# A change to a kernel

A Trainium2 kernel in raw Bass. Each change is traced through the code before it is run; then its result is given, and at the end why.

## The inputs

From the reference program:

~~~python
D_MODEL = 1024
BATCH = 1
SEQ = 512
DEPTH = 1
DEC_BATCH = 8
DEC_SEQ = 8
PAST_LEN = 1024
PAGE_SIZE = 128
HEAD_DIM = 64
MIX_WIDTH = D_MODEL
GROUP_WIDTH = MIX_WIDTH // 4
N_GROUP_HEADS = GROUP_WIDTH // HEAD_DIM
H_RWKV = N_GROUP_HEADS
H_FOX = N_GROUP_HEADS
H_MOBA = N_GROUP_HEADS
H_SB = N_GROUP_HEADS
H_ATT = H_FOX + H_MOBA + H_SB
RWKV_DECAY_RANK = 64
RWKV_A_RANK = 64
RWKV_GATE_RANK = 128
N_RWKV_COLS = 3 * GROUP_WIDTH + RWKV_DECAY_RANK + RWKV_A_RANK + RWKV_GATE_RANK
N_IN = N_RWKV_COLS + 3 * H_ATT * HEAD_DIM + H_FOX
D_FF = 4 * D_MODEL
MOBA_BLOCK = 256
MOBA_TOPK = 3
Q_BLOCK = 128
MOBA_Q_BLOCK = 64
RMS_EPS = 1e-6
RWKV_GN_EPS = 64e-5
RWKV_DECAY_OFFSET = 0.5
FORGET_BIAS = 3.0
POOL_NUM = 5
POOL_DEN = 4
kernel_name = 'hybrid_rwkv7_fox_moba_stickbreaking_step'
~~~

The reference program's inputs, by name, type and shape:

~~~text
x_prompt: float32 [1, 512, 1024]
x_sample: float32 [8, 8, 1024]
cache_kv: float32 [1, 80, 128, 2, 12, 64]
cache_logf: float32 [1, 80, 128, 4]
state_wkv: float32 [1, 8, 4, 64, 64]
state_shift: float32 [1, 8, 1024]
page_table: int32 [8, 8]
attn_norm: float32 [1, 1024]
w_in: float32 [1, 1024, 3332]
rwkv_mu: float32 [1, 1024]
rwkv_w0: float32 [1, 256]
rwkv_w_up: float32 [1, 64, 256]
rwkv_a0: float32 [1, 256]
rwkv_a_up: float32 [1, 64, 256]
rwkv_g_up: float32 [1, 128, 256]
rwkv_k_k: float32 [1, 256]
rwkv_k_a: float32 [1, 256]
rwkv_r_k: float32 [1, 4, 64]
rwkv_gn_w: float32 [1, 256]
rwkv_gn_b: float32 [1, 256]
q_norm: float32 [1, 8, 64]
k_norm: float32 [1, 8, 64]
b_forget: float32 [1, 4]
w_out: float32 [1, 1024, 1024]
mlp_norm: float32 [1, 1024]
w_mlp_up: float32 [1, 1024, 4096]
w_mlp_down: float32 [1, 4096, 1024]
~~~

## The kernel

This version passes the check below. Parts that the changes do not touch are left out, as marked.

~~~python
from contextlib import ExitStack
import numpy as np
import concourse.bass as bass
from concourse import mybir
F32 = mybir.dt.float32
I32 = mybir.dt.int32
F32R = mybir.dt.float32r
ALU = mybir.AluOpType
ACT = mybir.ActivationFunctionType
AX = mybir.AxisListType
D = 1024
SEQ, DB, DT = 512, 8, 8
NS = DB * DT
T = SEQ + NS
# ... lines 15 to 38 left out
K_ID, K_ONE, K_CAU, K_STR, K_ID64 = 0, 128, 256, 384, 512
K_IOTA = 576
N_CST = 580
# ... lines 42 to 49 left out
def constants():
    p = np.arange(128)
    cst = np.zeros((128, N_CST), np.float32)
    cst[:, K_ID:K_ID + 128] = np.eye(128)
    cst[:, K_ONE:K_ONE + 128] = (p[:, None] // 64 == p[None, :] // 64)
    cst[:, K_CAU:K_CAU + 128] = np.where(p[None, :] <= p[:, None], 0, NEG)
    cst[:, K_STR:K_STR + 128] = np.where(p[None, :] < p[:, None], 0, NEG)
    q = p % 64
    t = np.arange(64)
    cst[:, K_ID64:K_ID64 + 64] = (q[:, None] == t[None, :])
# ... lines 60 to 86 left out
    cst[:, K_IOTA:K_IOTA + 4] = np.arange(1, 5)
    return cst, rc, sc, pcst
def build(nc, d, o):
    ctx = ExitStack()
    with ctx:
# ... lines 92 to 95 left out
        cst = sb("cst", [128, N_CST])
# ... lines 97 to 108 left out
        with ExitStack() as before:
            W, HM, QK, AR = (before.enter_context(nc.sbuf_tensor(n, shape, F32)) for n, shape in (
# ... lines 111 to 123 left out
        U = sb("U", [128, 16, T], F32R)
# ... lines 125 to 127 left out
        PS = ctx.enter_context(nc.psum_tensor("PS", [128, 8 * 512], F32))
        ident = cst[:, K_ID:K_ID + 128]
        ones_head = cst[:, K_ONE:K_ONE + 128]
# ... lines 131 to 145 left out
        xin = ARf[:, 2 * D:7 * D].rearrange("p (t c) -> p t c", t=5)
# ... lines 147 to 152 left out
        xs = ARf[:, 16 * T:16 * T + 5 * D].rearrange("p (t c) -> p t c", t=5)
# ... lines 154 to 160 left out
        rstd = small[:, 5:10]
# ... lines 162 to 238 left out
        in_const = sem("in_const")
        in_cst = sem("in_cst")
# ... lines 241 to 258 left out
        xs_ready = sem("xs_ready")
# ... lines 260 to 537 left out
        AFTER = {n: [("L", L_AT.index(n))] for n in L_AT}
        ORDER = []
        for n in range(A_FROM):
            ORDER += [("R", n)] + AFTER.get(n, [])
        PLAN = """
            As0 R23 R24 R25 Ap0 Ay0 As1 R26 R27 Ap1 R28 R29 Ay1 As2 R30 R31 R32 R33 R34 R35 R36 R37 R38 Ap2 Ay2 R39
            R40 As3 R41 R42 Ap3 R43 R44 Ay3 R45 R46 As4 R47 R48 Ap4 R49 Ay4 As5 R50 R51 R52 R53 R54 R55 R56 R57 Ap5
            R58 R59 R60 R61 R62 R63 R64 Ay5 As6 R65 Ap6 Ay6 As7 B0 R66 Ap7 R67 R68 B1 Ay7 R69 R70 As8 R71 R72 Ap8
            Ay8 As9 R73 R74 G0 G1 Ap9 G2 K0 G3 K1 G4 Ay9 K2 As10 K3 Ap10 Ay10 K4 As11 K5 Ap11 K6 Ay11 K7 As12 K8
            Ap12 K9 K10 K11 Ay12 K12 K13 As13 K14 Ap13 K15 Ay13 As14 K16 K17 K18 Ap14 K19 Ay14 K20 K21 K22 As15 K23
            K24 N0 S0 Ap15 Ay15 P0 M0 As16 K25 Ap16 K26 Q0 K27 Ay16 X0 K28 X1 K29 As17 K30 Ap17 Ay17 K31 As18 X2 K32
            K33 Ap18 K34 Ay18 K35 K36 As19 V0 K37 K38 V1 Ap19 K39 Ay19 K40 As20 K41 V2 V3 Ap20 Ay20 K42 As21 V4 K43
            Ap21 K44 V5 Ay21 K45 K46 As22 V6 K47 N1 Ap22 V7 Ay22 S1 As23 V8 Ap23 V9 Ay23 P1 As24 Ap24 F0 O0 T0 M1 X3
            Ay24 As25 Q1 Ap25 O1 X4 X5 Ay25 O2 V10 O3 V11 V12 V13 V14 V15 V16 V17 V18 V19 F1 T1
        """
        KINDS = [t.rstrip("0123456789") for t in PLAN.split()]
        ORDER += [(kind, int(t[len(kind):])) for kind, t in zip(KINDS, PLAN.split())]
        TURNED_EARLY = [next(i for what, i in ORDER[ORDER.index(("N", n)):] if what == "Ap") for n in range(NB_G)]
        PAGES = [(ORDER.index(("K", 3 * s)), "K", s) for s in range(NB_G * NPG)]
        PAGES += [(ORDER.index(("V", g * (NJ + 1) + p + 1)), "V", g * NPG + p) for g in range(NB_G) for p in range(NPG)]
        PAGES = [(kind, s) for at, kind, s in sorted(PAGES)]
        SPARE = {("V", NPG + 4): 4, ("V", NPG + 5): 5, ("V", NPG + 6): 6}
        RING = [x for x in PAGES if x not in SPARE]
        def page_slot(kind, s):
            return SPARE[kind, s] if (kind, s) in SPARE else RING.index((kind, s)) % 4
        def page_home(kind, s):
            return ring4[page_slot(kind, s)]
        def page_wait(eng, kind, s):
            at = page_slot(kind, s)
            same = [x for x in PAGES[:PAGES.index((kind, s)) + 1] if page_slot(*x) == at]
            eng.wait_ge(in_page[at], 64 * len(same))
        def load_pages(eng, kind, s):
            at = page_slot(kind, s)
            g, p = divmod(s, NPG)
            homes = [page_at(eng, (NG_B * g + bb) * NPG + p) for bb in range(NG_B)]
            if at == 4:
                eng.wait_ge(spt_ps, NJ)
            elif at > 4:
                eng.wait_ge(s_ps, NU)
                eng.wait_ge(zn_ps, 2)
            elif RING.index((kind, s)) >= 4:
                was, before = RING[RING.index((kind, s)) - 4]
                if was == "K":
                    eng.wait_ge(kt_ps, 6 * (before + 1))
                else:
                    eng.wait_ge(spv_ps, NJ * (before // NPG) + before % NPG + 1)
            for bb in range(NG_B):
                src = d["cache_kv"][0, homes[bb], :, int(kind == "V"), :, :]
                eng.dma_start(ring4[at][:, bb, :], src.rearrange("n t h c -> (n t) (h c)")).then_inc(in_page[at], 64 // NG_B)
        def load_forgets(eng, first, landed):
            for n in range(first, DB * NPG, 2):
                b, p = divmod(n, NPG)
                eng.dma_start(Call[4 * b:4 * b + 4, p * PAGE:(p + 1) * PAGE],
                              d["logf_t"][page_at(eng, n), :, :].rearrange("n h t -> (n h) t")).then_inc(landed, 16)
        def unit_of(u):
            s, x = divmod(u, 3)
            g, p = divmod(s, NPG)
            return s, g, p, x
        block = ctx.enter_context(nc.Block())
        @block.sync
        def _(sp):
# ... lines 599 to 605 stand in the diff
                    sp.wait_ge(*piece_used(i - 2))
                c0, cols = P_COLS[i]
                sp.dma_start(piece_raw(i), w_in[:, :, c0:c0 + cols]).then_inc(in_w[i % 2], 16)
            def load_mlp(q):
                if q >= 4 and quad_of(q - 2) is not None:
                    sp.wait_ge(s_lo, N_T + 4 * quad_of(q - 2) + 3)
                elif q >= 4:
                    sp.wait_ge(w_hi, split_at(q - 2))
                    sp.wait_ge(w_lo, split_at(q - 2))
                    r, i = divmod(q - 2, 8)
                    if i >= 4:
                        n, g = divmod(i - 4, 2)
                        sp.wait_ge(*((y_ps, 10 * r + 5 * n + 1) if g else (dn_used, 4 * r + 2 * n + 1)))
                landed = in_up[q] if q < 2 else in_raw[q % 2]
                sp.dma_start(mlp_place(Wraw, q), mlp[q]).then_inc(landed, 16)
            for n in range(3):
# ... lines 622 to 627 stand in the diff
            sp.wait_ge(xT_ps, 5)
            sp.dma_start(lora[:, 0:256], d["lora_wa"]).then_inc(in_lora, 16)
            sp.dma_start(lora[:, 256:512], d["rwkv_g_up"][0]).then_inc(in_lora, 16)
            sp.dma_start(knorm, d["k_norm"].rearrange("l h d -> l (h d)").to_broadcast([128, 512])).then_inc(in_kn, 16)
            for i in range(2, 9):
                load_piece(i)
            sp.wait_ge(qkv_ps, 30)
            sp.dma_start(rc[:, RC_KEPT:], d["rc"][:, RC_KEPT:]).then_inc(in_rc, 16)
            sp.dma_start(Wf[:, prompt_c:prompt_c + N_PC], d["pcst"]).then_inc(in_pc, 16)
            sp.dma_start(X4[:, 0:1024], d["s0"]).then_inc(in_s0, 16)
            sp.wait_ge(cT_ready, 1)
            sp.dma_start(sums_out, cT).then_inc(cT_out, 16)
# ... lines 640 to 646 stand in the diff
            sp.wait_ge(masked_ready, 2)
            sp.dma_start(rc[:, 0:N_SC], d["sc"]).then_inc(in_sc, 16)
            sp.wait_ge(c_ps, AT["Y", 1] + 1)
            load_pages(sp, *PAGES[2])
            sp.wait_ge(c_ps, AT["SS", 1] + 1)
            load_pages(sp, "K", 1)
            sp.wait_ge(rw_done, 1)
            for kind, s in PAGES[3:-1]:
                load_pages(sp, kind, s)
            sp.wait_ge(pv_ps, NU)
            sp.dma_start(four(out_raw[1]), w_out_piece(1)).then_inc(in_wo[1], 16)
            load_pages(sp, *PAGES[-1])
            sp.wait_ge(spt_ps, NB_G * NJ)
            for i in range(2, 4):
                sp.dma_start(four(out_raw[i]), w_out_piece(i)).then_inc(in_wo[i], 16)
            sp.wait_ge(stored, 16 * 12)
            sp.wait_ge(yt_ps, NB_G)
            for t in OUT_TILES:
                sp.dma_start(x2[0:TILES[t][1], t, :], xrows(t)).then_inc(in_resid, 16)
            for q in range(2):
                load_mlp(q)
            sp.wait_ge(o_ps, 10)
            for q in range(2, NM):
                load_mlp(q)
            for i, (t0, nr) in enumerate(TILES):
                sp.wait_ge(y_ready, 10 * NR - 4 + i)
                sp.dma_start(orows("y", i, 0, D), x2[0:nr, i, :]).then_inc(y_stored, 16)
            sp.wait_ge(y_stored, 16 * 5)
            sp.wait_ge(stored, 16 * (5 + 5 + 2))
            sp.wait_ge(k_out, 16 * 5)
            sp.wait_ge(k_out1, 16 * 5)
            sp.wait_ge(shift_out, 16 * 2)
        @block.gpsimd
        def _(pool):
            pool.wait_ge(shift_ev, 1)
            pool.dma_start(o["shift_prompt"], shift_sb[0:1, :]).then_inc(shift_out, 16)
            pool.dma_start(o["shift_sample"], shift_sb[1:9, :]).then_inc(shift_out, 16)
            for g in (2, 3):
                pool.wait_ge(qk_normed, 5 * (g + 1))
                for i, (t0, nr) in enumerate(TILES):
# ... lines 687 to 693 stand in the diff
                pool.dma_start(orows("kv", i, AW, 2 * AW).rearrange("n (h c) -> n h c", h=2),
                               ring[0:nr, :, i, :]).then_inc(stored, 16)
            pool.wait_ge(logf_ready, 1)
            for i, (t0, nr) in enumerate(TILES):
                pool.dma_start(orows("logf", i, 0, 4), logf[0:nr, 4 * i:4 * i + 4]).then_inc(stored, 16)
            pool.wait_ge(rw_done, 1)
            pool.dma_start(o["wkv_prompt"], X4[:, 3648:3776]).then_inc(stored, 16)
            pool.dma_start(o["wkv_sample"], X4[:, 0:1024]).then_inc(stored, 16)
            pool.wait_ge(zn_ps, 2)
            pool.wait_ge(zn_ev, 2)
            pool.dma_start(four(out_raw[0]), w_out_piece(0)).then_inc(in_wo[0], 16)
        @block.tensor
        def _(pe):
            mm, turn = nc.tensor.matmul, nc.tensor.transpose
            pe.wait_ge(in_cst, 16)
            def turn_row(i):
                t0, nr = TILES[i]
                pe.wait_ge(xs_ready, i + 1)
                if i >= 2:
# ... lines 713 to 720 stand in the diff
            def mm3(out, lhs, rhs, start, stop, skip=False):
                (lH, lL), (rH, rL) = lhs, rhs
                mm(out, lH, rH, start=start, stop=False, skip_group_check=skip)
                mm(out, lH, rL, start=False, stop=False, skip_group_check=skip)
                return mm(out, lL, rH, start=False, stop=stop, skip_group_check=skip)
            def normed(k, t):
                return HR[:, k, t], hL[k // 6][:, k % 6, t]
            def tile(g, t):
                n, i = N_AT[g, t], g + 3
                t0, nr = TILES[t]
                if n >= 4:
                    pe.wait_ge(qkv_ev, n - 3)
                if n == 2:
                    pe.wait_ge(p_ready, 8)
                bank = (n % 4) * 512
                if t == 4:
                    piece_wait(pe, i)
                elif t == 0:
                    pe.wait_ge(g_hi, 3 + i)
                    pe.wait_ge(g_lo, 3 + i)
                for k in range(KT):
                    if t < 4:
                        last = mm3(PS[:, bank:bank + QW[g]], normed(k, slice(t0, t0 + nr)),
                                   (piece_hi(i)[:, k, :], piece_lo(i)[:, k, :]), k == 0, k == KT - 1)
                        continue
                    for rows, c0, c1 in ((slice(0, NS), 0, QH), (slice(64, 64 + NS), QH, QW[g])):
                        last = mm(PS[rows, bank:bank + c1 - c0], hs[k // 6][:, k % 6, :], piece_raw(i)[:, k, c0:c1],
                                  start=(k == 0), stop=(k == KT - 1), skip_group_check=True)
                last.then_inc(qkv_ps, 1)
            def mixed_half(m, a):
                i, c = m // 3, slice((m % 3) * 128, (m % 3 + 1) * 128)
                if m < 3 or m % 3 == 0:
                    pe.wait_ge(g_hi, m + 1 if m < 3 else 3 + i)
                    pe.wait_ge(g_lo, m + 1 if m < 3 else 3 + i)
                if m >= 3:
                    pe.wait_ge(p_ready, m - 2)
                out = pair((m + 1) % 3 + 1)
                for k in range(KT):
                    last = mm3(out[:, a, :], (piece_hi(i)[:, k, c], piece_lo(i)[:, k, c]),
                               normed(k, slice(a * 288, (a + 1) * 288)), k == 0, k == KT - 1)
                return last
            pe.wait_ge(hT_ready, 3)
            mixed_half(0, 0)
            turn_row(4)
            mixed_half(1, 0)
            pe.wait_ge(hT_ready, 5)
            mixed_half(0, 1).then_inc(p_ps, 1)
            mixed_half(1, 1).then_inc(p_ps, 1)
            for m in range(2, 8):
                if m == 7:
                    tile(0, 4)
                mixed_half(m, 0)
                mixed_half(m, 1).then_inc(p_ps, 1)
            def turn_qk(g, tiles):
                for t in tiles:
                    t0, nr = TILES[t]
                    r = g * 5 + t
                    pe.wait_ge(qk_normed, r + 1)
                    if r >= 4:
                        pe.wait_ge(tr_ev, r - 3)
                    base = (4 + r % 4) * 512
                    for j in range(3):
                        last = turn(PS[:, base + j * 128:base + j * 128 + nr],
                                    ring[0:nr, g % 2, t, j * 128:(j + 1) * 128], ident[0:nr, 0:nr])
                    last.then_inc(tr_ps, 1)
            def head_sums(j0, slot_n):
                for a in range(2):
                    j = j0 + a
                    if j >= 2:
                        pe.wait_ge(hs_ev, j - 1)
                    src = slot(slot_n)[:, a, :]
                    for hf in range(2):
                        last = mm(pair(2 + j % 2)[:, hf, :], ones_head, src[:, hf * 288:(hf + 1) * 288], start=True, stop=True)
                    last.then_inc(hs_ps, 1)
            def lora_products(a):
                if a == 0:
                    pe.wait_ge(lact, 2)
                    pe.wait_ge(in_lora, 32)
                    pe.wait_ge(shift_ev, 1)
                else:
                    pe.wait_ge(lora_ev, 2 * a)
                for hf in range(2):
                    cols = slice(hf * 288, (hf + 1) * 288)
                    if a == 2:
                        for j in range(2):
                            last = mm(pair(2 + j)[:, hf, :], lora[:, 256 + j * 128:256 + (j + 1) * 128], xm[:, 7, cols],
                                      start=True, stop=True)
                        continue
                    for i, rows in enumerate((slice(0, 64), slice(64, 128))):
                        last = mm(pair(2 + i)[:, hf, :], lora[rows, a * 128:(a + 1) * 128], xm[rows, 6, cols],
                                  start=True, stop=True)
                last.then_inc(lora_ps, 1)
            tile(0, 0)
            pe.wait_ge(p_ready, 8)
            for m in range(8):
                last = turn(PS[0:9, 2048 + m * 128:2048 + (m + 1) * 128], pT[:, m, SEQ - 1:T:DT], ident)
            last.then_inc(shift_ps, 1)
            tile(0, 1)
            tile(1, 4)
            for a, x in enumerate(((0, 2), (0, 3), (1, 0))):
                lora_products(a)
                tile(*x)
            tile(1, 1)
            pe.wait_ge(lora_ev, 6)
            turn_qk(0, range(4))
            tile(1, 2)
            turn_qk(0, [4])
            tile(2, 4)
            tile(1, 3)
# ... lines 830 to 835 stand in the diff
            head_sums(2, 13)
            tile(2, 2)
            pe.wait_ge(hs_ev, 4)
            turn_qk(1, range(4))
            tile(3, 4)
            turn_qk(1, [4])
            tile(2, 3)
            for g in (3, 4):
                for t in range(3):
                    tile(g, t)
                turn_qk(g - 1, range(4))
                tile(g + 1, 4)
                turn_qk(g - 1, [4])
                tile(g, 3)
            for t in range(4):
                tile(5, t)
            pe.wait_ge(ops_ready, 1)
            pe.wait_ge(qkv_ev, 30)
            def begin(kind, a, *after):
                n = AT[kind, a]
                need = max([AT[x, a] + 1 for x in after] + ([n - 1] if n >= 2 else []), default=0)
                evacuated(pe, need)
                return (n % 2) * 1024
            def per_chunk(base, a, A, B, chunks=range(NCH), start=True, stop=True):
                for c in chunks:
                    for h in (slice(0, 64), slice(64, 128)):
                        last = mm(PS[h, base + c * CH:base + (c + 1) * CH], chunked(A)[h, a, c, :],
                                  B(h, a, c) if callable(B) else chunked(B)[h, a, c, :], start=start, stop=stop)
                return last
            def eye(h, a, c):
                return cst[h, K_ID:K_ID + 128][:, h]
            def rwkv_products():
                for kind, A, B in (("LT", 8, 1), ("L", 1, 8), ("ArbT", 8, 4), ("LkT", 3, 1), ("ArkT", 3, 4),
                                   ("Vt", 6, eye), ("KQt", 1, eye), ("BEt", 9, eye), ("KEt", 5, eye)):
                    for a in range(2):
                        base = begin(kind, a)
                        per_chunk(base, a, A, B).then_inc(c_ps, 1)
                        yield
                for lev in range(5):
                    for a in range(2):
                        base = begin(f"W{lev}", a, "L" if lev == 0 else f"dX{lev - 1}", "KEt")
                        pe.wait_ge(ltm_ready, 2 * lev + a + 1)
                        per_chunk(base, a, 3, 2).then_inc(c_ps, 1)
                        yield
                    if lev < 4:
                        for a in range(2):
                            base = begin(f"dX{lev}", a, f"W{lev}")
                            per_chunk(base, a, 8, 5).then_inc(c_ps, 1)
                            yield
                    for a in range(2):
                        base = begin(f"dXT{lev}", a, f"W{lev}")
                        per_chunk(base, a, 5, 8).then_inc(c_ps, 1)
                        yield
                for kind, A, B, after in (("T1", 7, 14, ()), ("HT", 15, 8, ("dXT4",)), ("H", 8, 15, ()), ("G", 8, 9, ("T1",))):
                    for a in range(2):
                        base = begin(kind, a, *after)
                        per_chunk(base, a, A, B).then_inc(c_ps, 1)
                        yield
                for a in range(2):
                    base = begin("MT", a, "H")
                    per_chunk(base, a, 1, 17, range(8)).then_inc(c_ps, 1)
                    yield
                for a in range(2):
                    base = begin("N", a, "G")
                    for c in range(8):
                        per_chunk(base, a, 18, 14, [c], stop=False)
                        last = per_chunk(base, a, 17, 19, [c], start=False)
# ... lines 903 to 905 left out
                for c in range(1, 8):
                    n = AT[f"seq{c}", 0]
                    evacuated(pe, n)
                    for a in range(2):
                        for h in (slice(0, 64), slice(64, 128)):
                            last = mm(PS[h, (n % 2) * 1024 + a * 64:(n % 2) * 1024 + (a + 1) * 64],
                                      chunked(2)[h, a, c, :], chunked(5)[h, a, c, :], start=True, stop=True)
                    last.then_inc(c_ps, 1)
                    mm(PS[:, 512:768], ident, cst[:, 0:256], start=True, stop=True)
# ... lines 915 to 917 left out
                for a in range(2):
                    base = begin("U", a)
                    evacuated(pe, AT["seq7", 0] + 1)
                    per_chunk(base, a, 0, 5, range(1, 8))
                    for h in (slice(0, 64), slice(64, 128)):
                        for b in range(DB):
                            last = mm(PS[h, base + 8 * CH:base + 9 * CH], hexp[h, a, b, :], S0[h, a, b, :],
# ... lines 925 to 927 left out
                for a in range(2):
                    base = begin("Y", a, "U")
                    for c in range(NCH):
                        per_chunk(base, a, 9, 11, [c], stop=False)
                        if 1 <= c < 8:
                            per_chunk(base, a, 5, 4, [c], start=False, stop=False)
                        if c == 8:
                            for h in (slice(0, 64), slice(64, 128)):
                                for b in range(DB):
                                    c0 = SEQ + b * DT
                                    mm(PS[h, base + c0:base + c0 + DT], S0[h, a, b, :], slot(4)[h, a, c0:c0 + DT],
                                       start=False, stop=False, skip_group_check=True)
                        last = per_chunk(base, a, 14, 12, [c], start=False)
# ... lines 941 to 943 left out
                for a in range(2):
                    base = begin("SS", a)
                    for h in (slice(0, 64), slice(64, 128)):
                        mm(PS[h, base:base + 512], chunked(17)[h, a, 8, :], uexp[h, a, :, :], start=True, stop=False)
                        last = mm(PS[h, base:base + 512], chunked(18)[h, a, 8, :], hexp[h, a, :, :], start=False, stop=True)
                    last.then_inc(c_ps, 1)
                    yield
                for kind, src, after in (("GM", 6, "Y"), ("GV", 14, "GM")):
                    for a in range(2):
                        begin(kind, a, after)
                        out = pair(AT[kind, a] % 2)
                        for hf in range(2):
                            last = mm(out[:, hf, :], ones_head, slot(src)[:, a, hf * 288:(hf + 1) * 288], start=True, stop=True)
                        last.then_inc(c_ps, 1)
                        yield
            def log_sums(n):
                if n == 1:
                    pe.wait_ge(tr_ev, 20)
                    pe.wait_ge(logf_ready, 1)
                    for i in range(4):
                        turn(PS[0:4, 2048 + i * 128:2048 + (i + 1) * 128], logf[:, 4 * i:4 * i + 4], ident)
                    pe.wait_ge(lfx_ready, 1)
                    mm(PS[0:32, 2560:2560 + NS], lfx, ident[0:NS, 0:NS], start=True, stop=True).then_inc(lt_ps, 1)
            def scores(u):
# ... lines 968 to 976 left out
                for h in range(2):
                    rows = slice(64 * h, 64 * h + 64)
                    last = mm(PS[:, (4 + h) * 512:(4 + h) * 512 + nk], qT[rows, j, qt * 128:(qt + 1) * 128],
                              kT[rows, j, 0:nk], start=True, stop=True)
                last.then_inc(s_ps, 1)
            def turn_p(u):
# ... lines 983 to 992 left out
                for h in range(2):
                    for k in range(qt + 1):
                        last = turn(PS[:, (bank + h) * 512 + k * 128:(bank + h) * 512 + (k + 1) * 128],
                                    Pp[:, u % NP_, h, k * 128:(k + 1) * 128], ident)
                    last.then_inc(pt_ps, 1)
            def times_v(u):
                qt, j = UNITS[u]
                pe.wait_ge(pt_ev, 2 * (u + 1))
                for k in range(qt + 1):
                    for h in range(2):
                        last = mm(PS[64 * h:64 * h + 64, turned_at(u) * 512:turned_at(u) * 512 + 128], V(k, (2 * j + h) * HD, HD),
                                  PTp[:, h, k * 128:(k + 1) * 128], start=(k == 0), stop=(k == qt))
                last.then_inc(pv_ps, 1)
            def turn_keys(u):
# ... lines 1007 to 1009 left out
                for m in (2 * u, 2 * u + 1):
                    if m >= 2:
                        pe.wait_ge(kt_ev, m - 1)
                    for bb in range(NG_B):
                        last = turn(PS[:, (m % 2) * 512 + bb * 128:(m % 2) * 512 + (bb + 1) * 128],
                                    page_home("K", s)[:, bb, (m % 6) * 128:(m % 6 + 1) * 128], ident)
# ... lines 1016 to 1018 left out
            def forget(g, k0, n):
                mm(z_part(0, n), rc[0:32, S_HB + 128 * g:S_HB + 128 * (g + 1)], Call[:, k0:k0 + n], start=True, stop=False)
            def score_keys(u):
# ... lines 1022 to 1029 left out
                for k in range(2):
                    for bb in range(NG_B):
                        last = mm(z_part(x)[32 * bb:32 * bb + 32], qbd[:, 2 * x + k, NG_B * g + bb, :],
# ... lines 1033 to 1035 left out
            def score_new(g):
                for x in range(3):
# ... lines 1038 to 1041 left out
                    for k in range(2):
                        last = mm(z_part(x, NS), qbd[:, 2 * x + k, NG_B * g:NG_B * (g + 1), :], kT[:, 2 * x + k, SEQ:T],
                                  start=(k == 0 and x > 0), stop=(k == 1))
                last.then_inc(zn_ps, 1)
            def turn_probs(g, j):
# ... lines 1047 to 1052 left out
                for x in range(3):
                    last = turn(PS[0:nk, 3 * 512 + x * 128:3 * 512 + (x + 1) * 128], Z[g][x][:, j * 128:j * 128 + nk], ident)
                last.then_inc(spt_ps, 1)
            def times_values(g, j):
# ... lines 1057 to 1067 left out
                for x in range(3):
                    for bb in range(NG_B):
                        rows = slice(32 * bb, 32 * bb + 32)
                        cols = [(x * 256, 256)] if j < NPG or x != 1 else [(256, 128), (384, 128)]
                        for c0, cn in cols:
                            v = page_home("V", s)[:, bb, c0:c0 + cn] if j < NPG else V(4, c0, cn)[0:NS]
                            last = mm(PS[rows, 6 * 512 + c0:6 * 512 + c0 + cn],
# ... lines 1075 to 1077 left out
            def turn_result(g):
                pe.wait_ge(ys_ready, 3 * g + 3)
                for i in range(6):
                    last = turn(PS[:, 6 * 512 + i * 128:6 * 512 + (i + 1) * 128], Ys[:, i * 128:(i + 1) * 128], ident)
                last.then_inc(yt_ps, 1)
            def sample_output(g, ks):
                bank = o_bank(0, g)
                for kt in ks:
# ... lines 1086 to 1088 left out
                    for half, rows in enumerate((slice(0, NS), slice(64, 64 + NS))):
                        last = mm(PS[rows, bank * 512:bank * 512 + 256], mixT[:, kt, SEQ:T],
# ... lines 1091 to 1094 left out
            def early_output(t):
# ... lines 1096 to 1102 left out
                for k in range(4):
                    last = mm(PS[:, bank * 512:(bank + 1) * 512], mixT[:, k, t0:t0 + nr], four(out_raw[0])[:, k, :],
# ... lines 1105 to 1167 left out
            def turn_normed(p):
# ... lines 1169 to 1174 left out
                for k in range(KT):
                    last = turn(PS[:, h2_at(p, k):h2_at(p, k) + nr], xs[0:nr, i, k * 128:(k + 1) * 128], ident[0:nr, 0:nr])
# ... lines 1177 to 1187 left out
            def up_part(f, a):
# ... lines 1189 to 1194 left out
                for k in range(KT):
                    mm(out, wH[:, k, c], h2H[:, k, t], start=(k == 0), stop=False)
                    mm(out, wH[:, k, c], h2L[:, k, t], start=False, stop=False)
                pe.wait_ge(w_lo, q + 1)
                for k in range(KT):
                    last = mm(out, wL[:, k, c], h2H[:, k, t], start=False, stop=(k == KT - 1))
# ... lines 1201 to 1227 left out
            def quad(i):
                r, j = i // 4 + 1, i % 4
                X, Z, Y, B = (quad_bank(i, n) for n in range(4))
# ... lines 1231 to 1268 left out
            def down(r):
                for n in range(2):
                    for g in range(2):
# ... lines 1272 to 1278 left out
                        for at, t in enumerate(token_order(r, n)):
# ... lines 1280 to 1291 left out
                            for k in range(4):
# ... lines 1293 to 1298 left out
                                for h, rows in enumerate((slice(0, NS), slice(64, 64 + NS))):
                                    last = mm(PS[rows, bank * 512:bank * 512 + 256], us[:, kt, :],
# ... lines 1301 to 1314 left out
        def _(act):
# ... lines 1316 to 1322 left out
            link(f(rstd, ssq, ACT.Sqrt, scale=1.0 / D, bias=eps))
            def row_deviation(i):
                t0, nr = TILES[i]
                act.wait_ge(in_x[i], 16)
                f(xs[0:nr, i, :], xin[0:nr, i, :], ACT.Square, accum_out=ssq[0:nr, i:i + 1]).then_inc(squares, 1)
                act.wait_ge(squares, i + 1)
                f(rstd[0:nr, i:i + 1], ssq[0:nr, i:i + 1], ACT.Sqrt, scale=1.0 / D, bias=eps[0:nr]).then_inc(std_ready, 1)
# ... lines 1330 to 1601 left out
            def square_rows(p):
# ... lines 1603 to 1605 left out
                f(xs[0:nr, i, :], x2[0:nr, i, :], ACT.Square, accum_out=ssq[0:nr, i:i + 1]).then_inc(x2_ssq, 1)
                act.wait_ge(x2_ssq, p + 1)
                f(rstd[:, i:i + 1], ssq[:, i:i + 1], ACT.Sqrt, scale=1.0 / D, bias=eps).then_inc(x2_std, 1)
# ... lines 1609 to 1667 left out
                    act.wait_ge(u_lo, n - 1)
                square_u(n, relu[:, n % 2, :], uf[:, n % 2, :], us[:, n, :])
                if n % 2:
                    split_hi(n // 2 + 2)
                if n >= 4:
                    act.wait_ge(s_sum, n - 3)
                    src = t_block(Tf, (6, 5, 6, 7)[n - 4])
                    f(t_block(TF, n - 4), src, ACT.Copy).then_inc(s_hi, 1)
            split_hi(6)
            split_hi(7)
            form_hi(0, 0)
            form_hi(0, 1)
            for r in range(1, NR):
                for j in range(4):
                    i = 4 * (r - 1) + j
                    if j == 0:
                        form_hi(i, 2)
                    form_hi(i, 3)
                    if j:
                        relu_crossed(i - 1)
                        square_quad(i - 1, 1)
                    copy_p1(i)
                    if j:
                        square_quad(i - 1, 0)
                    if j < 3:
                        form_hi(i + 1, 0)
                        form_hi(i + 1, 1)
                    else:
                        split_hi(8 * r + 4)
                    relu_last(i)
                    relu_first(i)
                    if j < 3:
                        form_hi(i + 1, 2)
                relu_crossed(i)
                square_quad(i, 1)
                square_quad(i, 0)
                for at in range(5, 8):
                    split_hi(8 * r + at)
                if r < NR - 1:
                    form_hi(i + 1, 0)
                    form_hi(i + 1, 1)
        @block.vector
        def _(dve):
            steps = [0]
            def link(ins):
                steps[0] += 1
                ins.then_inc(v_step, 1)
                dve.wait_ge(v_step, steps[0])
            tt, ts, stt = nc.vector.tensor_tensor, nc.vector.tensor_scalar, nc.vector.scalar_tensor_tensor
            copy, red, recip = nc.vector.tensor_copy, nc.vector.tensor_reduce, nc.vector.reciprocal
            ttr = nc.vector.tensor_tensor_reduce
            MUL, ADD, SUB, MAX, MIN = ALU.mult, ALU.add, ALU.subtract, ALU.max, ALU.min
            def col(c):
                return prm[:, c:c + 1]
            link(nc.vector.memset(small[:, 0:128], 0.0))
            link(nc.vector.memset(small[:, 16:52], 1.0))
            link(nc.vector.memset(small[:, 264:300], 1.0))
            link(nc.vector.memset(eps, RMS_EPS))
            link(nc.vector.memset(onec, 1.0))
            nc.vector.memset(gneps, GN_EPS).then_inc(init, 1)
            def scale_input(i):
# ... lines 1729 to 1735 stand in the diff
                dve.wait_ge(xT_ps, i + 1)
                if i >= 2:
                    dve.wait_ge(hT_ready, i - 1)
                tt(hf[:, i % 2, :, 0:nr], PS[:, base:base + 1024].rearrange("p (k t) -> p k t", k=8)[:, :, 0:nr],
                   prm[:, C_AN:C_AN + 8].unsqueeze(2).to_broadcast([128, 8, nr]), MUL).then_inc(h_f, 1)
            def rows_low(i):
                t0, nr = TILES[i]
                dve.wait_ge(h_hi, i + 1)
                for n, k in enumerate((slice(0, 6), slice(6, 8))):
                    ins = tt(hL[n][:, :, t0:t0 + nr], hf[:, i % 2, k, 0:nr], HR[:, k, t0:t0 + nr].bitcast(F32), SUB)
                ins.then_inc(hT_ready, 1)
            def piece_low(i):
                dve.wait_ge(g_hi, 3 + i)
                if i >= 3:
                    dve.wait_ge(qkv_ps, N_AT[i - 3, 4] + 1)
                tt(piece_lo(i), piece_raw(i), piece_hi(i).bitcast(F32), SUB).then_inc(g_lo, 1)
            def first_low(n):
                dve.wait_ge(g_hi, n + 1)
# ... lines 1754 to 1759 stand in the diff
                    take_turned(i - 1)
                if i >= 2:
                    rows_low(i - 2)
            first_low(0)
            rows_low(2)
            scale_input(4)
            first_low(1)
            take_turned(3)
            take_turned(4)
            rows_low(3)
# ... lines 1770 to 1776 stand in the diff
            def mix(m):
                dve.wait_ge(p_ready, m + 1)
                x, p = xm[:, m, :], pT[:, m, :]
                xs4, ps4 = (z[:, SEQ:].rearrange("p (b t) -> p b t", t=DT) for z in (x, p))
                tt(x[:, 1:SEQ], p[:, 0:SEQ - 1], p[:, 1:SEQ], SUB).then_inc(v_step, 1)
                ts(x[:, 0:1], p[:, 0:1], -1.0, None, MUL).then_inc(v_step, 1)
                tt(xs4[:, :, 1:DT], ps4[:, :, 0:DT - 1], ps4[:, :, 1:DT], SUB).then_inc(v_step, 1)
                tt(xs4[:, :, 0:1], shift0[:, m, :].unsqueeze(2), ps4[:, :, 0:1], SUB).then_inc(v_step, 1)
                steps[0] += 4
                dve.wait_ge(v_step, steps[0])
                ins = stt(x, x, col(C_MU + m), p, MUL, ADD)
                if m == 7:
                    ins.then_inc(xm_ready, 1)
                else:
                    ins.then_inc(v_step, 1)
                    steps[0] += 1
            for m in range(5):
                mix(m)
            piece_low(2)
            mix(5)
            mix(6)
            piece_low(3)
            mix(7)
            dve.wait_ge(xm_ready, 1)
            dve.wait_ge(v_step, steps[0])
            dve.wait_ge(shift_ps, 1)
            copy(shift_sb, PS[0:9, 2048:3072]).then_inc(shift_ev, 1)
            link(nc.vector.memset(reset, 1.0))
            link(nc.vector.memset(reset[:, 0:SEQ:CH], 0.0))
            link(nc.vector.memset(reset[:, SEQ:T:DT], 0.0))
            def sums(g, t):
                nr = TILES[t][1]
                nh = (6, 2)[g % 2]
                if t == 4 and g >= 2:
                    dve.wait_ge(qstd_ready, g - 1)
                elif t < 4 and g >= 1:
                    dve.wait_ge(qstd_ready, g)
                r = R_AT[g, t]
                dve.wait_ge(sq_ready, r + 1)
                red(qss[0:nr, deviation_at(g, t), 0:nh], sqtmp[0:nr, r % 3, 0:nh * HD].rearrange("p (h c) -> p h c", c=HD),
                    AX.X, ADD).then_inc(sq_used, 1)
            def norm_scale(g):
                nh = (6, 2)[g % 2]
                dve.wait_ge(qstd_ready, g + 1)
                link(recip(qrs[:, g % 2:g % 2 + 5], qrs[:, g % 2:g % 2 + 5]))
                for t, (t0, nr) in enumerate(TILES):
                    x = ring[0:nr, g % 2, t, 0:nh * HD]
                    x3 = x.rearrange("p (h c) -> p h c", c=HD)
                    ins = tt(x3, x3, qrs[0:nr, deviation_at(g, t), 0:nh].unsqueeze(2).to_broadcast([nr, nh, HD]), MUL)
                    if g >= 2:
                        link(ins)
                        if g == 2 and t == 0:
                            dve.wait_ge(in_kn, 16)
                        ins = tt(x, x, knorm[0:nr, (g - 2) * QC:(g - 2) * QC + nh * HD], MUL)
                    ins.then_inc(qk_normed, 1)
            def take_qk(g, tiles):
                for t in tiles:
                    t0, nr = TILES[t]
                    r = g * 5 + t
                    dve.wait_ge(tr_ps, r + 1)
                    src = PS[:, (4 + r % 4) * 512:(4 + r % 4) * 512 + QC].rearrange("p (j t) -> p j t", j=3)[:, :, 0:nr]
# ... lines 1838 to 1853 left out
            link(ts(slot(8), slot(8), DECAY, None, MUL))
            for a in range(2):
                link(nc.vector.tensor_tensor_scan(slot(0)[:, a, :], reset, slot(8)[:, a, :], 0.0, MUL, ADD))
            for a in range(2):
                link(ts(slot(11)[:, a, :], slot(5)[:, a, :], col(C_KK + a), None, MUL))
# ... lines 1859 to 1866 left out
            for a in range(2):
                link(ts(slot(13)[:, a, :], slot(9)[:, a, :], col(C_KA + a), omka[:, a:a + 1], MUL, ADD))
            link(tt(slot(5), slot(5), slot(13), MUL))
            link(tt(slot(13), slot(4), slot(5), MUL))
            for a in range(2):
                ins = ts(slot(13)[:, a, :], slot(13)[:, a, :], col(C_RK + a), None, MUL)
# ... lines 1873 to 1876 left out
            for a in range(2):
# ... lines 1878 to 1880 left out
                ts(halves(slot(12)[:, a, :]), pair(2 + a), 1e-24, None, MAX).then_inc(hs_ev, 1)
# ... lines 1882 to 1923 left out
            def log_sums(n):
                if n == 0:
# ... lines 1926 to 1928 left out
                    ts(ftmp, logf, -1.0, SP_MAX, MUL, MIN).then_inc(logf_in, 1)
# ... lines 1930 to 1935 left out
                else:
                    dve.wait_ge(lt_ps, 1)
                    dve.wait_ge(in_s0, 16)
                    link(ts(cT, PS[0:4, 2048:2048 + SEQ], -1.0, None, MUL))
# ... lines 1940 to 1944 left out
            def causal(n, m):
                link(nc.vector.memset(cm[n][:, 0:384], 0.0))
                link(copy(cm[n][:, 384:512], cst[:, m:m + 128]))
# ... lines 1948 to 1956 left out
            id64 = cst[:, K_ID64:K_ID64 + 64].unsqueeze(1).to_broadcast([128, NCH, 64])
            def rwkv_steps():
# ... lines 1959 to 1998 left out
                for a in range(2):
                    if a == 0:
                        evacuated(dve, AT["G", 1] + 1)
                    link(tt(chunked(2)[:, a, 0:8], cst[:, K_ID64:K_ID64 + 64].unsqueeze(1).to_broadcast([128, 8, 64]),
# ... lines 2003 to 2050 left out
            def rwkv_end():
# ... lines 2052 to 2054 left out
                for a in range(2):
                    link(ts(slot(6)[:, a, :], slot(6)[:, a, :], col(C_GW + a), col(C_GB + a), MUL, ADD))
# ... lines 2057 to 2061 left out
            def front(u):
# ... lines 2063 to 2070 left out
                if j < 4:
                    if j == 0:
                        if qt == 0:
                            dve.wait_ge(in_cb, 16 * 4)
                        link(tt(cbm, cb[:, :, nk - 128:nk], cst[:, K_CAU:K_CAU + 128].unsqueeze(1).to_broadcast([128, 4, 128]), ADD))
# ... lines 2076 to 2088 left out
                    ts(nmax[:, c:c + 2], nmax[:, c:c + 2], -1.0, None, MUL).then_inc(a_in, 1)
                else:
# ... lines 2091 to 2094 left out
                    ts(T1p[:, :, 0:nk], x, SP_MAX, None, MIN).then_inc(a_in, 1)
            def mid(u):
# ... lines 2097 to 2105 left out
                ts(nmax[:, c:c + 2].unsqueeze(2), t1[:, :, nk - 1:nk], -1.0, None, MUL).then_inc(sb_in, 1)
            def scale_p(u):
# ... lines 2108 to 2111 left out
                for h in range(2):
                    x = Pp[:, u % NP_, h, 0:(qt + 1) * 128]
                    ins = ts(x, x, rinv[:, c + h:c + h + 1], None, MUL)
# ... lines 2115 to 2160 left out
            def top_scores(g):
# ... lines 2162 to 2166 left out
                ts(T1, zs, SP_MAX, None, MIN).then_inc(z_low, 1)
                red(zmax[:, 3 * g:3 * g + 1], page_max, AX.X, MAX, negate=True).then_inc(z_max, 1)
            def choose_blocks(g):
# ... lines 2170 to 2175 left out
                link(ts(gsel, gate, gmin[:, 0:1], None, ALU.is_equal))
                link(tt(gsel, gsel, cst[:, K_IOTA:K_IOTA + NBLK], MUL))
                link(red(gmin[:, 1:2], gsel, AX.X, MAX))
                link(ts(block_bias[:, 0:NBLK], gsel, gmin[:, 1:2], NEG, ALU.is_equal, MUL))
# ... lines 2180 to 2183 left out
                ts(block_bias, block_bias, zmax[:, 3 * g + 1:3 * g + 2], None, ADD).then_inc(z_max, 1)
            def stick_scores(g):
# ... lines 2186 to 2190 left out
                ts(zmax[:, 3 * g + 2:3 * g + 3], T1[:, KEYS - 1:KEYS], -1.0, None, MUL).then_inc(z_sb, 1)
# ... lines 2192 to 2287 left out
            def scale_rows(p):
# ... lines 2289 to 2291 left out
                link(recip(rstd[:, i:i + 1], rstd[:, i:i + 1]))
                ts(xs[0:nr, i, :], x2[0:nr, i, :], rstd[0:nr, i:i + 1], None, MUL).then_inc(x2s_ready, 1)
# ... lines 2294 to 2378 left out
            def partial_sums(i):
                r, j = i // 4 + 1, i % 4
                X, Z, Y, B = (PS[:, quad_bank(i, n) * 512:quad_bank(i, n) * 512 + 288] for n in range(4))
# ... lines 2382 to 2443 left out
def kernel(**inputs):
# ... lines 2445 to 2447 left out
    cst, rc, sc, pcst = constants()
# ... lines 2449 to 2462 left out
    arrays.update(cst=cst, rc=rc, sc=sc, pcst=pcst, prm=prm)
# ... lines 2464 to 2481 left out
~~~

## The check

Each version is built for the chip and then run in the instruction-level simulator with its race detector on. The run must end, and the outputs must be finite and agree with the reference within bounds. A version can fail by a data race, a semaphore race, a deadlock, NaN or inf, wrong values, a read of memory that it has not written, or a refusal by the build. The simulator fills memory that was never written with NaN and refuses most reads of bytes that still belong to an earlier tile.

## Change 1, to the kernel above

~~~diff
--- before.py
+++ after.py
@@ -599,7 +599,7 @@
             for i, (t0, nr) in enumerate(TILES):
                 sp.dma_start(xin[0:nr, i, :], xrows(i)).then_inc(in_x[i], 16)
                 if i == 0:
-                    sp.dma_start(cst[:, :], d["cst"]).then_inc(in_cst, 16)
+                    sp.dma_start(cst[:, 0:K_ONE], d["cst"][:, 0:K_ONE]).then_inc(in_cst, 16)
                     sp.dma_start(prm[:, :], d["prm"]).then_inc(in_prm, 16)
             def load_piece(i):
                 if i >= 2:
@@ -622,6 +622,7 @@
                 cols = slice(n * 128, (n + 1) * 128)
                 sp.dma_start(piece_raw(0)[:, :, cols], w_in[:, :, cols]).then_inc(in_wp[n], 16)
             load_piece(1)
+            sp.dma_start(cst[:, K_ONE:], d["cst"][:, K_ONE:]).then_inc(in_const, 16)
             sp.dma_start(rc[:, 0:RC_KEPT], d["rc"][:, 0:RC_KEPT]).then_inc(in_rc, 16)
             sp.dma_start(small[:, 128:192], d["shift0"]).then_inc(in_const, 16)
             sp.dma_start(pt_sb[:, :], d["page_table"].rearrange("(o b) n -> o (b n)", o=1)).then_inc(in_const, 16)
@@ -640,7 +641,7 @@
             sp.wait_ge(cT_out, 16)
             for h in range(4):
                 sp.dma_start(cb[:, h, :], sums_out[h:h + 1, :].to_broadcast([128, SEQ])).then_inc(in_cb, 16)
-            sp.wait_ge(in_const, 16 * 2)
+            sp.wait_ge(in_const, 16 * 3)
             load_forgets(sp, 0, in_lf)
             sp.wait_ge(c_ps, AT["U", 1] + 1)
             load_pages(sp, "K", 0)
@@ -687,7 +688,7 @@
                     c0 = (g - 2) * QC
                     pool.dma_start(orows("kv", i, c0, c0 + QC), ring[0:nr, g % 2, i, :]).then_inc((k_out, k_out1)[g - 2], 16)
             pool.wait_ge(qkv_ps, 30)
-            pool.wait_ge(in_const, 16 * 2)
+            pool.wait_ge(in_const, 16 * 3)
             load_forgets(pool, 1, in_lfp)
             pool.wait_ge(qkv_ev, 30)
             for i, (t0, nr) in enumerate(TILES):
@@ -713,8 +714,8 @@
                     pe.wait_ge(h_f, i - 1)
                 base = (i % 2) * 1024
                 for k in range(KT):
-                    last = turn(PS[:, base + k * 128:base + k * 128 + nr], xs[0:nr, i, k * 128:(k + 1) * 128],
-                                ident[0:nr, 0:nr])
+                    last = mm(PS[:, base + k * 128:base + k * 128 + nr], xin[0:nr, i, k * 128:(k + 1) * 128], xs[0:nr, i, 0:nr],
+                              start=True, stop=True)
                 last.then_inc(xT_ps, 1)
             for i in range(4):
                 turn_row(i)
@@ -830,6 +831,7 @@
             tile(2, 0)
             pe.wait_ge(kksq_ready, 1)
             pe.wait_ge(tr_ev, 5)
+            pe.wait_ge(in_const, 16 * 3)
             head_sums(0, 12)
             tile(2, 1)
             pe.wait_ge(bonus_in, 1)
@@ -1729,7 +1731,7 @@
                 t0, nr = TILES[i]
                 dve.wait_ge(std_ready, i + 1)
                 link(recip(rstd[0:nr, i:i + 1], rstd[0:nr, i:i + 1]))
-                ts(xs[0:nr, i, :], xin[0:nr, i, :], rstd[0:nr, i:i + 1], None, MUL).then_inc(xs_ready, 1)
+                ts(xs[0:nr, i, 0:nr], ident[0:nr, 0:nr], rstd[0:nr, i:i + 1], None, MUL).then_inc(xs_ready, 1)
             def take_turned(i):
                 t0, nr = TILES[i]
                 base = (i % 2) * 1024
@@ -1754,6 +1756,7 @@
                 c = slice(n * 128, (n + 1) * 128)
                 tt(piece_lo(0)[:, :, c], piece_raw(0)[:, :, c], piece_hi(0)[:, :, c].bitcast(F32), SUB).then_inc(g_lo, 1)
             dve.wait_ge(in_prm, 16)
+            dve.wait_ge(in_cst, 16)
             for i in range(4):
                 scale_input(i)
                 if i:
@@ -1770,7 +1773,7 @@
             rows_low(4)
             first_low(2)
             piece_low(1)
-            dve.wait_ge(in_const, 16 * 2)
+            dve.wait_ge(in_const, 16 * 3)
             ts(omka, prm[:, C_KA:C_KA + 2], -1.0, 1.0, MUL, ADD).then_inc(v_step, 1)
             steps[0] += 1
             link(ts(gq, prm[:, C_QN:C_QN + 6], HD ** -0.5, None, MUL))
~~~

### Trace

1. The hunks in order.
 - SP prologue: the `in_cst` load shrinks to columns 0..127 of `cst`.
 - After `load_piece(1)`: columns 128..579 are loaded on `in_const`.
 - SP and Pool: the `in_const` waits go from 32 to 48.
 - PE `turn_row`: a transpose of `xs` becomes a matmul of `xin` by `xs[0:nr, i, 0:nr]`, in banks 0 to 3.
 - PE before `head_sums(0, 12)`: a wait for `in_const` 48.
 - DVE `scale_input`: writes `ident * rstd` into nr columns of `xs`, where it had scaled the whole row.
 - DVE: an `in_cst` wait before the loop, and `in_const` 48 before `omka`.

2. Does the new product give the old value? With `lhsT = xin[0:nr, i, 128 columns]` and `rhs = xs[0:nr, i, 0:nr]`, the output is `xin.T @ rhs`, of shape 128 by nr. `constants()` puts `np.eye(128)` at K_ID, so `ident[0:nr, 0:nr]` times the per-partition `rstd` is a diagonal matrix with 1/std of row t at (t, t). Output element (c, t) is `xin[t, c] * rstd[t]` plus exact zeros. For i=0, nr is 128; for i=4, nr is 64, giving K=64, N=64 and 128 output rows. That is the transposed scaled row `take_turned` reads with `[:, :, 0:nr]`. The values agree up to float32 rounding.

3. Is the matmul legal? Both operands are views of `ARf`, hence of one dtype, both start at partition 0, and N is at most 128. Chunk k starts at column `base + k*128`: k=0..3 fill one bank and k=4..7 the next, so no output crosses a bank.

4. Do eight `start=True` products, four in a bank, damage one another? The Trainium skill's PSUM page says a first matmul clears the written bits over the bank but leaves the data, and that trouble comes only when a later matmul of a still open group adds. Each of these is a one-product group with `stop=True`, so nothing adds afterwards. `turn_row(4)` falls between `mixed_half(0, 0)` and `mixed_half(1, 0)`, but each half finishes its K loop with `stop=(k == KT - 1)` and uses pairs from `pair((m + 1) % 3 + 1)`, here 2 and 3, against columns 0..1023 for i=4.

5. Is the input to the matmul ready? PE waits `xs_ready >= i + 1`, incremented by the DVE `ts`. That `ts` comes after `dve.wait_ge(std_ready, i + 1)`, and `std_ready` is incremented by ACT after `act.wait_ge(in_x[i], 16)`. So the DMA write of `xin[i]` is ordered before PE's new read through ACT and DVE. The matmul reads only `xs[0:nr, i, 0:nr]`, just the part `ts` writes; the stale squares in the other columns are never used. ACT's Square writes of those columns precede `std_ready`, so the DVE overwrite is ordered too.

6. `xin` now lives longer: until PE finishes tile i, not until DVE scales it. Can anything overwrite it in between? `xin` is `ARf` columns 2048..7167 and `xs` is 9216..14335, since 16*576 = 9216, so the two do not overlap. Candidate writers visible in the text:
 - `hf` is written by `take_turned(0)` before `turn_row(4)` has read tile 4. Its placement is in left-out lines; for tile i the writer waits `xT_ps >= i + 1`, yet tiles above i are still unread, in the old version by DVE as well.
 - `pT` and `xm` come from `p_ps`. Its first increment is on `mixed_half(0, 1)`, issued by PE after `turn_row(4)`; the skill's tensor page says matmuls complete in program order, so every `xin` read is over.
 - `rows_low` writes `hL`, and `first_low(0)` writes `piece_lo(0)` with tiles 3 and 4 possibly pending. The placements of these are left out. `first_low(0)` precedes `scale_input(4)` on DVE, so a clash with tile 4 would have damaged the input already; a clash confined to earlier tiles cannot be seen here.
 - The SP loads of pieces 0 and 1 run without waiting for the rows, and the later SP loads of `lora` and `knorm` stand after `sp.wait_ge(xT_ps, 5)`.
No printed writer overtakes the new reads.

7. Is `ident` there for its new DVE reader? The added `dve.wait_ge(in_cst, 16)` stands before the `scale_input` loop, and DMA 0 covers columns 0..127, the whole of `ident`. PE keeps `pe.wait_ge(in_cst, 16)` first, which covers its transposes and `eye`.

8. Who reads columns from 128 up before the second DMA? On PE, `ones_head` is first used in `head_sums(0, 12)`, right after the new wait; the filler `cst[:, 0:256]` and the GM and GV sums come later on that queue. On DVE, `causal`, `id64`, the K_CAU add and K_IOTA stand below the `omka` wait of 48. Earlier DVE work reads `prm`, `xin`, PSUM and the piece buffers. No printed ACT line reads `cst`; its left-out lines cannot be read here.

9. Semaphore arithmetic: `in_const` receives 16 from the `cst` remainder, 16 from `small[:, 128:192]` and 16 from `pt_sb`, which is 48. All four printed waits ask 48, the total, so a partial mix cannot satisfy one. The skill's DMA page warns that a shared count can be met by mixed increments below the total; that case is gone with 48. An old threshold of 32 in left-out lines would be unsafe, but none is printed.

10. Can the new waits block? The remainder DMA follows `load_piece(1)`, whose wait is under `if i >= 2`, so it issues at once. DVE's wait on `in_cst` depends on an SP DMA issued right after row tile 0. PE's wait for 48 needs only SP prologue loads. No cycle forms.

11. Weighing: the riskiest access is PE's longer read of `xin` while DVE and ACT move on; the in-order matmuls before the first `p_ps` increment, and the `xT_ps` wait on SP, close it for the printed writers. The split constants are covered by 48 everywhere it shows. What remains is a left-out placement or wait. The forecast is a pass.

Verdict before the run: it passes the check (chance of passing: 86 in 100).

### Result

The version passed the check. It also gave the right result on a Trainium2 chip.

## Why change 1 passed

A near version failed with a semaphore race:

~~~text
SemaphoreRace: SP (I-63) increments semaphore 101:in_cst from 16 to 32 and is not ordered after PE (I-3107)'s wait for it >= 16, which can be met by SP (I-53) (incremented it to 16) and also by this update: on hardware the wait may pass after either.
~~~

From that version to this one:

~~~diff
--- before.py
+++ after.py
@@ -623,5 +623,5 @@
                 sp.dma_start(piece_raw(0)[:, :, cols], w_in[:, :, cols]).then_inc(in_wp[n], 16)
             load_piece(1)
-            sp.dma_start(cst[:, K_ONE:], d["cst"][:, K_ONE:]).then_inc(in_cst, 16)
+            sp.dma_start(cst[:, K_ONE:], d["cst"][:, K_ONE:]).then_inc(in_const, 16)
             sp.dma_start(rc[:, 0:RC_KEPT], d["rc"][:, 0:RC_KEPT]).then_inc(in_rc, 16)
             sp.dma_start(small[:, 128:192], d["shift0"]).then_inc(in_const, 16)
@@ -642,5 +642,5 @@
             for h in range(4):
                 sp.dma_start(cb[:, h, :], sums_out[h:h + 1, :].to_broadcast([128, SEQ])).then_inc(in_cb, 16)
-            sp.wait_ge(in_const, 16 * 2)
+            sp.wait_ge(in_const, 16 * 3)
             load_forgets(sp, 0, in_lf)
             sp.wait_ge(c_ps, AT["U", 1] + 1)
@@ -689,5 +689,5 @@
                     pool.dma_start(orows("kv", i, c0, c0 + QC), ring[0:nr, g % 2, i, :]).then_inc((k_out, k_out1)[g - 2], 16)
             pool.wait_ge(qkv_ps, 30)
-            pool.wait_ge(in_const, 16 * 2)
+            pool.wait_ge(in_const, 16 * 3)
             load_forgets(pool, 1, in_lfp)
             pool.wait_ge(qkv_ev, 30)
@@ -720,5 +720,4 @@
             for i in range(4):
                 turn_row(i)
-            pe.wait_ge(in_cst, 32)
             def mm3(out, lhs, rhs, start, stop, skip=False):
                 (lH, lL), (rH, rL) = lhs, rhs
@@ -833,4 +832,5 @@
             pe.wait_ge(kksq_ready, 1)
             pe.wait_ge(tr_ev, 5)
+            pe.wait_ge(in_const, 16 * 3)
             head_sums(0, 12)
             tile(2, 1)
@@ -1774,5 +1774,5 @@
             first_low(2)
             piece_low(1)
-            dve.wait_ge(in_const, 16 * 2)
+            dve.wait_ge(in_const, 16 * 3)
             ts(omka, prm[:, C_KA:C_KA + 2], -1.0, 1.0, MUL, ADD).then_inc(v_step, 1)
             steps[0] += 1
~~~

The change splits the load of `cst` into two DMAs, and the place where it could most easily break is the semaphore that the second one increments.

In the near version the remainder also went to `in_cst`. The message says that SP (I-63) takes it "from 16 to 32" and is not ordered after PE (I-3107)'s wait for 16, which SP (I-53) can meet "and also by this update". PE's first wait is `pe.wait_ge(in_cst, 16)`, and nothing makes SP hold the second load until that wait has passed or until the first load has landed.

In the version that passes, the remainder is `d["cst"][:, K_ONE:]).then_inc(in_const, 16)`. `in_cst` then has one printed increment, so 16 can only mean that the identity has landed. `in_const` has three increments of 16, and its printed waits are `16 * 3`, the full total, so no subset of them meets a wait. PE's wait of 48 before `head_sums(0, 12)` takes the place of `pe.wait_ge(in_cst, 32)` and orders `ones_head` after its load.

The rule that a wait must not also be met by an increment that is ordered neither after the wait nor after the increments it counts fits the message. The DMA page supports it: with two DMAs in flight on one semaphore, early completions of one can fill the count for the other.

The trace in hindsight. Step 9 decided it: three increments of 16 against waits of 48. Step 7 supplied the other half, that `in_cst` guards only columns 0..127.

Two details of the trace are false, and neither changes the forecast. Step 8 lists `xin` among the early DVE reads, but the changed `scale_input` reads `ident` and `rstd` instead; `ident` is columns 0..127, which `in_cst` covers. Step 6 says that when `hf` is written for tile i the tiles above i were unread by DVE in the old version as well; the printed order puts `scale_input(i + 1)` before `take_turned(i)`, so DVE had already read tile i + 1, and only the new version can leave that tile unread. The column sums hold: 2048..7167 for `xin` and 9216..14335 for `xs`.

Step 6 rested partly on left-out lines for where `hf`, `hL` and the piece buffers lie, and steps 8 and 9 on left-out ACT lines and waits. The pass settles for the simulator that none of these raced or read columns too early. The chip run gave the right result, which is evidence on the values there and does not by itself rule out a rare race.

To carry over. When one DMA is split in two, check that the second part does not increment a semaphore on which an engine still waits for the first part's lower count, unless it is ordered after the first part has landed, and that every wait on the semaphore it joins asks the new total, unless each increment the wait does not count is ordered after the wait or after the increments it counts.
